# A change to a kernel

A Trainium2 kernel in raw Bass. Each change is traced through the code before it is run; then its result is given, and at the end why.

## The inputs

From the reference program:

~~~python
D_MODEL = 1024
BATCH = 1
SEQ = 256
DEPTH = 2
GRID_W = 64
CTX_LEN = 256
ROPE_THETA = 10000.0
NORM_EPS = 1e-6
SUBLN_EPS = 1e-5
LN_EPS = 1e-5
Q_BLOCK = 128
A_GROUPS = 8
A_WIDTH = D_MODEL // 2
A_GROUP_DIM = A_WIDTH // A_GROUPS
A_CHUNK = 128
B_HEADS = 4
B_HEAD_DIM = 64
B_V_DIM = 2 * B_HEAD_DIM
B_WIDTH = B_HEADS * B_V_DIM
B_QK = B_HEADS * 2 * B_HEAD_DIM
EVEN_IN = 3 * A_WIDTH + 2 * B_QK + 2 * B_WIDTH
EVEN_MIX = A_WIDTH + B_WIDTH
EVEN_SPLITS = (A_WIDTH, 2 * A_WIDTH, 3 * A_WIDTH, 3 * A_WIDTH + B_QK,
               3 * A_WIDTH + 2 * B_QK, 3 * A_WIDTH + 2 * B_QK + B_WIDTH)
C_HEADS = 8
C_NOPE = 128
C_ROPE = 64
C_V = 128
C_Q_RANK = 256
C_KV_RANK = 128
C_WIDTH = C_HEADS * C_V
ODD_IN = C_Q_RANK + C_KV_RANK + C_ROPE + C_WIDTH
ODD_SPLITS = (C_Q_RANK, C_Q_RANK + C_KV_RANK, C_Q_RANK + C_KV_RANK + C_ROPE)
N_EVEN = (DEPTH + 1) // 2
N_ODD = DEPTH // 2
F32 = jnp.float32
HEAD_DIM = 64
HEADS_A = 8
HEADS_B = 8
HEADS_C = 8
WIDTH = HEADS_A * HEAD_DIM
def setup_inputs(seed=0):
    out = dict(first_inputs(seed))
    for name, value in second_inputs(seed + 1).items():
        if name != "x":
            out[name + "_2"] = value
    return out
def setup_inputs(seed=0):
    import zlib
    import numpy as np
    out = dict(_drawn_inputs(seed))
    spreads = {}
    factors = {'norm_w': 8.0,
     'ada_b': 5.768,
     'a_bs': 8.0,
     'a_ln_w': 8.0,
     'a_ln_b': 8.0,
     'b_lq1': 8.0,
     'b_lk1': 4.053,
     'b_lq2': 189.136,
     'b_lk2': 8.0,
     'b_subln_w': 8.0,
     'c_q_norm_w': 8.0,
     'c_wq_b': 2.697,
     'c_kv_norm_w': 8.0,
     'final_w': 2.702,
     'norm_gain_2': 4.118,
     'forget_bias_2': 2.866}
    for name, (base, spread) in spreads.items():
        noise = np.random.default_rng([zlib.crc32(name.encode()), seed]).standard_normal(out[name].shape)
        drawn = base * np.exp(spread * noise) if base else spread * noise
        out[name] = __import__('jax').numpy.asarray(drawn.astype(out[name].dtype))
    for name, factor in factors.items():
        out[name] = (out[name] * factor).astype(out[name].dtype)
    return out
~~~

## The kernel

This version passes the check below. Parts that the changes do not touch are left out, as marked.

~~~python
from contextlib import ExitStack
import numpy as np
import concourse.bass as bass
import concourse.mybir as mybir
F32 = mybir.dt.float32
F32R = mybir.dt.float32r
I32 = mybir.dt.int32
ALU = mybir.AluOpType
ACT = mybir.ActivationFunctionType
AX_X = mybir.AxisListType.X
P = 128
D = 1024
KT = D // P
# ... lines 14 to 31 left out
N_SMALL = 64 + N_FEW
# ... lines 33 to 35 left out
LAYERS_2 = 2
# ... lines 37 to 46 left out
def constants():
    pos = np.arange(SEQ)
    half = B_HEAD_DIM // 2
    inv = np.float32(10000.0) ** (-np.arange(0, half, 2, dtype=np.float32) / np.float32(half))
    row = (pos // GRID_W).astype(np.float32)[:, None] * inv[None, :]
    col = (pos % GRID_W).astype(np.float32)[:, None] * inv[None, :]
# ... lines 53 to 56 left out
    ang2 = pos.astype(np.float32)[:, None] * inv2[None, :]
# ... lines 58 to 100 left out
C0, C1, C2 = len(L0_CHUNKS), len(L1_CHUNKS), len(B2_CHUNKS)
B1_CHUNKS = L0_CHUNKS + L1_CHUNKS
CB = C0 + C1
# ... lines 104 to 112 left out
RB = len(STREAM1)
POS_OF_CHUNK = {x[1]: r for r, x in enumerate(STREAM1) if x[0] == "w"}
# ... lines 115 to 125 left out
    if _c in ADA_OF_SLOT:
        G1.append(("adat", ADA_OF_SLOT[_c], "dve", None))
GB = len(G1)
G1_OF = {(k, i): g for g, (k, i, e, c) in enumerate(G1)}
G2 = [(k, i, e, c) for c, ch in enumerate(B2_CHUNKS) for k, i, e in chunk_groups(*ch)]
G2_OF = {(k, i): g for g, (k, i, e, c) in enumerate(G2)}
NG2 = len(G2)
def running(groups):
    count, out = {"act": 0, "dve": 0}, []
    for _, _, e, _ in groups:
        count[e] += 1
        out.append(count[e])
    return out, count
FREE1, FREED1 = running(G1)
FREE2, FREED2 = running(G2)
LAST_OF_CHUNK1 = {c: g for g, (_, _, _, c) in enumerate(G1)}
LAST_OF_CHUNK2 = {c: g for g, (_, _, _, c) in enumerate(G2)}
LAST_GROUP = [LAST_OF_CHUNK1[c] for c in range(CB)]
LAST_GROUP += [GB + lay * NG2 + LAST_OF_CHUNK2[c] for lay in range(LAYERS_2) for c in range(C2)]
NADA_SPLIT = 4
assert C2 % NRAW == 0 and C2 % NSPLIT == 0 and NG2 % NBANK == 0
AHEAD = 2
X_STAT = 5
X_TILES = {0: (0, 1, 2, 3), 1: (4, 5), 2: (6, 7)}
L0_IN, L0_DRAIN = 28, 2
L1_IN, L1_DRAIN = 18, 3
L0_UNITS = {15: [0], 16: [1]}
L0_UNITS.update({s: [2 * (s - 16), 2 * (s - 16) + 1] for s in range(17, 24)})
L1_UNITS = {9: [0], 10: [1], 11: [2, 3]}
L1_UNITS.update({s: [2 * (s - 12) + 4, 2 * (s - 12) + 5] for s in range(12, 18)})
def slot_units(table, u):
    return next(us for us in table.values() if u in us)
LN_STAT, LN_RSTD, LN_APPLY, MIX_SLOT, WS_SLOT = 6, 9, 10, 13, 9
HEAD_STAT = {23 + h: h for h in range(B_HEADS)}
HEAD_END = {24 + h: h for h in range(B_HEADS)}
L0_SPLITS = {25: [4], 26: [5, 0], 27: [6, 1], 28: [7, 2], 29: [3]}
MIX_ORDER = [i for s in sorted(L0_SPLITS) for i in L0_SPLITS[s]]
L1_SPLITS = {}
for _s, _us in L1_UNITS.items():
    for _u in _us:
        if _u % 2 == 1:
            L1_SPLITS.setdefault(_s + 3, []).append(_u // 2)
# ... lines 168 to 174 stand in the diff
TOPK_SLOT = 12
B2_IN, B2_DRAIN = C2 - KT, 2
MERGE_SLOT = {B2_CHUNKS.index(("branch", (2, mp))) + 2: [2 * mp, 2 * mp + 1] for mp in range(4)}
ROPES1, ROPES2 = 2 * B_HEADS + 1 + 4, 1 + 4 + 2 * 8
def h_rope_index(kind, pair):
    before = sum(BRANCH_ORDER[p // 4] != FORGET for p in range(pair))
    return 5 + 2 * before + (kind == "k")
def gate_slot(b, m):
    return 6 * (m // 2 % 2) + 2 * b + m % 2
def norm_tile(layer, v):
    return (v // 2, v % 2) if layer == 0 else (v % KT, v // KT)
def is_turned(chunk):
    return chunk[0] in ("av", "bv", "v")
def turns_block1():
    out = [(-1, ("vec", 0))] + [(-1, ("x", k)) for k in range(KT)]
    for s in range(L0_IN + L0_DRAIN):
        out += [(s, ("p", u)) for u in L0_UNITS.get(s - 1, [])]
        if s in HEAD_STAT:
            out.append((s, ("hs", HEAD_STAT[s])))
        if 1 <= s <= L0_IN and is_turned(L0_CHUNKS[s - 1]):
            out.append((s, L0_CHUNKS[s - 1]))
        if s == WS_SLOT:
            out += [(s, ("ws", 0)), (s, ("ws", 1))]
    for s in range(L1_IN + 1):
        out += [(s, ("p1", u)) for u in L1_UNITS.get(s - 1, [])]
        if s == CQ_STAT:
            out.append((s, ("qs", 0)))
        if s == KV_STAT:
            out.append((s, ("ks", 0)))
    return out
def turns_block2():
    out = []
    for s in range(B2_IN):
        if s == 0:
            out.append((s, ("misc", 0)))
        if s == 2:
            out.append((s, ("cq", 0)))
        if s - 1 in HEAD_SLOT_OF:
            out.append((s, ("p", HEAD_SLOT_OF[s - 1])))
        if s >= 1 and is_turned(B2_CHUNKS[s - 1]):
            out.append((s, B2_CHUNKS[s - 1]))
        u = HEAD_SLOT_OF.get(s + 1)
# ... lines 217 to 221 left out
TB, NT2 = len(TR1), len(TR2)
# ... lines 223 to 226 left out
assert NT2 % 2 == 0 and len(TR1_OF) == TB and len(TR2_OF) == NT2
def weight_source(t, name, i, layer=None):
    def cols(w, c0, n):
        return w.rearrange("(k p) m -> p k m", p=P)[:, :, c0:c0 + n]
    ew, ow = t["even_w_in"][0], t["odd_w_in"][0]
    even0 = {"au": 0, "av": 512, "az": 1024, "bq": 1536, "bk": 2048, "bv": 2560, "bz": 3072}
    if name in even0:
        return cols(ew, even0[name] + P * i, P)
    if name == "eout":
        return cols(t["even_w_out"][0], P * i, P)
    if name == "cq":
        return cols(ow, P * i, P)
    if name == "ckv":
        return cols(ow, C_Q_RANK, P)
    if name == "kr":
        return cols(ow, C_Q_RANK + C_KV_RANK, C_ROPE)
    if name == "cz":
        return cols(ow, C_Q_RANK + C_KV_RANK + C_ROPE + P * i, P)
    if name == "wkv":
        return cols(t["c_wkv_b"][0], WEL * i, WEL)
    if name == "wq":
        return cols(t["c_wq_b"][0], 2 * C_QH * i, 2 * C_QH)
    if name == "oout":
        return cols(t["odd_w_out"][0], P * i, P)
    if name == "branch":
        b, mp = i
        return cols(t["w_branch_2"][layer, BRANCH_ORDER[b]], 2 * P * mp, 2 * P)
    if name == "out":
        return cols(t["w_out_2"][layer], P * i, P)
    w = t["w_in_2"][layer]
    if name == "qi":
        return cols(w, IDX0 + P * i, P)
    if name == "misc":
        return cols(w, MISC0, N_SMALL)
    if name == "merge":
        b, m = i
        return cols(w, MERGE0 + BRANCH_ORDER[b] * D + P * m, P)
    b, pair = i // 4, i % 4
    return cols(w, (4 * BRANCH_ORDER[b] + "qkvg".index(name)) * WIDTH + P * pair, P)
# ... lines 266 to 275 left out
def build_program(nc, t, out):
    with ExitStack() as ctx:
# ... lines 278 to 365 left out
        fbias = sb("fbias", [P, LAYERS_2, HEADS])
        misc_raw = prob[:, :, :].rearrange("p a (k m) -> p (a k) m", m=P)[:, :, 0:N_SMALL]
        key_parts = [w[:, 3072:4096].rearrange("p (k a m) -> p k a m", k=KT, a=2) for w in (m_hi, m_lo)]
        few_parts = [sb("few_hi", [P, KT, N_FEW], F32R), sb("few_lo", [P, KT, N_FEW], F32R)]
        misc_split = [(misc_raw[:, :, 0:HEAD_DIM].rearrange("p k (a m) -> p k a m", a=1).broadcast_to([P, KT, 2, HEAD_DIM]),
                       *key_parts), (misc_raw[:, :, HEAD_DIM:N_SMALL], few_parts[0][:], few_parts[1][:])]
# ... lines 372 to 374 left out
        x_in, vec_in, ident_in, const_in, ws_in, ln_in, lam_in, misc_in, stored = (
            sem("x_in"), sem("vec_in"), sem("ident_in"), sem("const_in"), sem("ws_in"), sem("ln_in"), sem("lam_in"),
            sem("misc_in"), sem("stored"))
# ... lines 378 to 381 left out
        hi_done, lo_done = sem("hi_done"), sem("lo_done")
        proj_done = sem("proj_done")
        freed = {"act": sem("freed_act"), "dve": sem("freed_dve")}
        tr_done, tr_free = sem("tr_done"), sem("tr_free")
# ... lines 386 to 401 left out
        misc_hi, misc_lo, misc_mm, misc_set = sem("misc_hi"), sem("misc_lo"), sem("misc_mm"), sem("misc_set")
# ... lines 403 to 412 left out
        def pos(c, lay):
            return POS_OF_CHUNK[c] if lay is None else RB + lay * C2 + c
        def chunk_at(r):
            if r >= RB:
                return B2_CHUNKS[(r - RB) % C2][0]
            return "ada" if STREAM1[r][0] == "ada" else B1_CHUNKS[STREAM1[r][1]][0]
        def source_at(r):
            if r >= RB:
                return weight_source(t, *B2_CHUNKS[(r - RB) % C2], (r - RB) // C2)
            if STREAM1[r][0] == "w":
                return weight_source(t, *B1_CHUNKS[STREAM1[r][1]])
# ... lines 424 to 426 left out
        def slot_items(s):
            extra = [POS_OF_ADA[ADA_OF_SLOT[s]] + half for half in range(2)] if s in ADA_OF_SLOT else []
            return extra + ([POS_OF_CHUNK[s]] if s < CB else [])
# ... lines 430 to 445 left out
        def weight_number(r):
            return CB + r - RB if r >= RB else STREAM1[r][1]
# ... lines 448 to 477 left out
        def _(sp):
            sp.dma_start(const[:, K_ID:K_ID + P], t["consts"][:, K_ID:K_ID + P]).then_inc(ident_in, 16)
            for n in range(2):
                sp.dma_start(x_tok[:, n, :], t["x"][0, P * n:P * n + P, :]).then_inc(x_in, 16)
                sp.dma_start(x_tok[:, 2 + n, :], t["ctx"][0, P * n:P * n + P, :]).then_inc(x_in, 16)
            for c0, src in ((V_C, t["c"].rearrange("a (k p) -> (a k) p", p=P)),
                            (V_CCTX, t["c_ctx"].rearrange("(k p) -> k p", p=P)),
                            (V_NORM, t["norm_w"].rearrange("l (k p) -> (l k) p", p=P)),
                            (V_ADAB, t["ada_b"].rearrange("l (k p) -> (l k) p", p=P)),
                            (V_FINAL, t["final_w"].rearrange("(k p) -> k p", p=P)),
                            (V_GAIN2, t["norm_gain_2"].rearrange("l (k p) -> (l k) p", p=P)),
                            (V_FGAIN2, t["final_gain_2"].rearrange("(k p) -> k p", p=P)),
                            (V_SUBLN, t["b_subln_w"]),
                            (V_QN, t["c_q_norm_w"].rearrange("l (k p) -> (l k) p", p=P)),
                            (V_KVN, t["c_kv_norm_w"])):
                sp.dma_start(vec_rows[c0:c0 + src.shape[0], :], src).then_inc(vec_in, 16)
            def load_raw(r):
                if r >= NRAW:
                    sp.wait_ge(lo_done, r - NRAW + 1)
                src = source_at(r)
                dst = raw[:, r % NRAW, 0:flat_len(r)].rearrange("p (k m) -> p k m", k=src.shape[1])
                sp.dma_start(dst, src).then_inc(landed[r % NRAW], 16)
            for r in range(RB + LAYERS_2 * C2):
                load_raw(r)
                if r == 2 * ADA_FIRST + 2:
                    for a, b in ((0, K_ID), (K_ID + P, K_END)):
                        sp.dma_start(const[:, a:b], t["consts"][:, a:b]).then_inc(const_in, 16)
                    for j, name in enumerate(("b_lq1", "b_lk1", "b_lq2", "b_lk2")):
                        sp.dma_start(lamt[:, j, :], t[name].broadcast_to([P, B_HEAD_DIM])).then_inc(lam_in, 16)
                    for lay in range(LAYERS_2):
                        sp.dma_start(fbias[:, lay, :], t["forget_bias_2"][lay:lay + 1].broadcast_to([P, HEADS]))\
                            .then_inc(lam_in, 16)
                    sp.dma_start(lnw, t["a_ln_w"].broadcast_to([P, A_WIDTH])).then_inc(ln_in, 16)
                    sp.dma_start(lnb, t["a_ln_b"].broadcast_to([P, A_WIDTH])).then_inc(ln_in, 16)
                    by_half = t["a_bs"][0].rearrange("(m e) q -> e m q", e=2)
                    for e in range(2):
                        sp.dma_start(bias_s.rearrange("p (m q) -> p m q", m=4)[64 * e:64 * e + 64],
                                     by_half[e:e + 1].broadcast_to([64, 4, P])).then_inc(ln_in, 16)
                    sp.dma_start(ws_raw, t["a_ws"][0].rearrange("g p q -> p g q")).then_inc(ws_in, 16)
            for i in range(2):
                sp.wait_ge(y_out, 2 * i + 2)
                sp.dma_start(out[0, P * i:P * i + P, :], y_tok[:, i, :]).then_inc(stored, 16)
            sp.wait_ge(stored, 32)
        @block.gpsimd
        def _(pool):
            pool.memset(ones[:], 1.0).then_inc(ones_set, 1)
# ... lines 524 to 541 stand in the diff
            def after(ins):
                steps[0] += 1
                ins.then_inc(act_step, 1)
                act.wait_ge(act_step, steps[0])
            def split_hi(r):
                if r >= RB + LAYERS_2 * C2:
                    return
                act.wait_ge(landed[r % NRAW], 16 * (r // NRAW + 1))
                if chunk_at(r) == "ada":
                    if STREAM1[r][1] >= 2:
                        act.wait_ge(proj_done, G1_OF[("ada", STREAM1[r][1] - 2)] + 1)
                elif weight_number(r) >= NSPLIT:
                    act.wait_ge(proj_done, LAST_GROUP[weight_number(r) - NSPLIT] + 1)
                for src, hi, _ in split_pieces(r):
                    last = nc.scalar.activation(hi, src, ACT.Copy)
                last.then_inc(hi_done, 1)
            def rsqrt(use, n, count, eps):
                nc.scalar.activation(rs_v[:, 0:n], tr[:, use % 2, 0:n], ACT.Identity, bias=eps[:, 0:1],
                                     scale=1.0 / count).then_inc(tr_free, 1)
                act.wait_ge(tr_free, use + 1)
                after(nc.scalar.activation(rs[:, 0:n], rs_v[:, 0:n], ACT.Ln))
                nc.scalar.activation(rs[:, 0:n], rs[:, 0:n], ACT.Exp, scale=-0.5).then_inc(rs_raw, 1)
            def square(s, k, src, n):
                if k >= 2:
                    act.wait_ge(sq_added, (KT - 2) * s + max(1, k - 2))
                return nc.scalar.activation(scr[:, k % 2, 0:n], src, ACT.Square)
            def norm_hi(u, k, cols, shift):
                act.wait_ge(n_tmp, u + 1)
                if shift is None:
                    nc.scalar.activation(h_hi[:, k, cols], ntmp[:, u % 4, :], ACT.Copy).then_inc(n_hi, 1)
                else:
                    nc.scalar.activation(h_hi[:, k, cols], ntmp[:, u % 4, :], ACT.Identity,
                                         bias=shift).then_inc(n_hi, 1)
            def turned(use, dst, src):
                act.wait_ge(tr_done, use + 1)
                nc.scalar.activation(dst, src, ACT.Copy).then_inc(tr_free, 1)
            def misc_split_hi(lay):
                act.wait_ge(misc_in, 16 * (lay + 1))
                for src, hi, _ in misc_split:
                    last = nc.scalar.activation(hi, src, ACT.Copy)
                last.then_inc(misc_hi, 1)
            def ada_evacuate(q):
                g = G1_OF[("ada", q)]
# ... lines 585 to 595 left out
            for q in range(ADA_FIRST):
                for k in X_TILES.get(q, ()):
                    use = TR1_OF[("x", k)]
                    act.wait_ge(tr_done, use + 1)
# ... lines 600 to 613 left out
            def l0_turned(use):
# ... lines 615 to 626 left out
                else:
                    act.wait_ge(tr_done, use + 1)
# ... lines 629 to 669 left out
            def product_hi(i):
                n = MIX_ORDER.index(i)
# ... lines 672 to 674 left out
            for s in range(L0_IN + L0_DRAIN):
# ... lines 676 to 682 left out
                if s + 1 in HEAD_STAT:
                    h = HEAD_STAT[s + 1]
                    act.wait_ge(o_set, 4 * h + 4)
                    if h >= 2:
                        act.wait_ge(tr_done, TR1_OF[("hs", h - 2)] + 1)
# ... lines 688 to 704 left out
                if s < L0_IN:
                    for r in slot_items(s + AHEAD):
# ... lines 707 to 712 left out
            for m in range(KT + 1):
# ... lines 714 to 716 left out
                if m < KT:
                    split_hi(POS_OF_CHUNK[L0_IN + m] + AHEAD)
            split_hi(POS_OF_CHUNK[C0] + AHEAD)
# ... lines 720 to 723 left out
            def l1_turned(use):
# ... lines 725 to 729 left out
                else:
                    n, cnt = (TOK, C_KV_RANK) if kind == "ks" else (SEQ, C_Q_RANK)
                    act.wait_ge(tr_done, use + 1)
# ... lines 733 to 738 left out
            def l1_evacuate(c):
                for kind, i, _ in chunk_groups(*L1_CHUNKS[c]):
# ... lines 741 to 743 left out
                    if kind == "ckv":
                        act.wait_ge(tr_done, TR1_OF[("qs", 0)] + 1)
# ... lines 746 to 769 left out
            for s in range(L1_IN + L1_DRAIN):
                if 1 <= s < L1_FREE:
                    split_hi(POS_OF_CHUNK[C0 + s] + AHEAD)
                while n_turn < TB and TURNS1[n_turn][0] == s - 1 and TR1[n_turn][0] not in PROBS:
# ... lines 774 to 784 left out
                if 1 <= s <= L1_IN:
                    l1_evacuate(s - 1)
                while n_turn < TB and TURNS1[n_turn][0] == s and TR1[n_turn][0] in PROBS:
                    l1_turned(n_turn)
                    n_turn += 1
                if L1_FREE <= s < L1_IN:
                    split_hi(POS_OF_CHUNK[C0 + s] + AHEAD)
# ... lines 792 to 797 left out
            for m in range(KT + 1):
# ... lines 799 to 803 left out
                if m < KT:
                    split_hi(POS_OF_CHUNK[C0 + L1_IN + m] + AHEAD)
                if m == MISC_M:
                    misc_split_hi(0)
            for lay in range(LAYERS_2):
# ... lines 809 to 839 left out
                def h_turned(use):
                    kind, i = TR2[use]
                    at = TB + lay * NT2 + use
                    src = tr[:, (TB + use) % 2, :]
                    if kind == "misc":
# ... lines 845 to 863 left out
                for s in range(B2_IN + B2_DRAIN):
# ... lines 865 to 872 left out
                    if s >= 2 and s - 2 < C2 and s <= B2_IN + 1 and B2_CHUNKS[s - 2][0] == "g":
# ... lines 874 to 879 left out
                    if 1 <= s <= B2_IN:
                        h_evacuate(s - 1)
                    while n_turn2 < NT2 and TURNS2[n_turn2][0] == s and TR2[n_turn2][0] in PROBS:
                        h_turned(n_turn2)
                        n_turn2 += 1
                    if s == MISC_SLOT and lay + 1 < LAYERS_2:
                        misc_split_hi(lay + 1)
                    if s == 2:
                        act.wait_ge(fx_set, lay + 1)
                        after(nc.scalar.activation(lfa, lf, ACT.Abs))
                        after(nc.scalar.activation(lfa, lfa, ACT.Exp, scale=-1.0))
                        nc.scalar.activation(lfa, lfa, ACT.Ln, bias=ones[:, 0:1]).then_inc(fe_set, 1)
                    if s < B2_IN:
                        split_hi(pos(s, lay) + AHEAD)
                    if s in IDX_SLOT:
                        n = IDX_SLOT[s]
                        act.wait_ge(is_done, lay * HEADS + n + 1)
                        if n >= 2:
                            act.wait_ge(is_acc, lay * 16 + 2 * (n - 1))
                        nc.scalar.activation(relu[:, n % 2, :], sc[:, n % 2, 0:384], ACT.Relu).then_inc(is_relu, 1)
                    u = HEAD_SLOT_OF.get(s)
                    if u is not None:
                        if u >= 2:
                            act.wait_ge(tr_done, TB + lay * NT2 + TR2_OF[("p", u - 2)] + 1)
                        for i, (a, b) in enumerate(((0, 128), (128, 384))):
                            act.wait_ge(neg_set, lay * 48 + 2 * u + i + 1)
                            col = 2 * (u % 4) + i
                            nc.scalar.activation(expd[:, u % 2, a:b], neg_s[:, u % 2, a:b], ACT.Exp, scale=-1.0,
                                                 bias=small[:, col:col + 1], accum_out=small[:, 8 + col:9 + col])\
                                .then_inc(exp2_set, 1)
                for m in range(KT + 1):
                    if m >= 1:
                        act.wait_ge(*freed_at(G2_OF[("out", m - 1)], lay))
                        square(3 + lay, m - 1, x_t[:, m - 1, LAT], SEQ).then_inc(sq_done, 1)
                    if m < KT:
                        split_hi(pos(B2_IN + m, lay) + AHEAD)
            for n in range(4):
                act.wait_ge(y_turned, n + 1)
                nc.scalar.activation(y_tok[:, n // 2, 512 * (n % 2):512 * (n % 2) + 512], tr[:, n % 2, :], ACT.Copy)\
                    .then_inc(y_out, 1)
        @block.vector
        def _(dve):
            steps = [0]
            def after(ins):
                steps[0] += 1
# ... lines 925 to 930 stand in the diff
                last.then_inc(lo_done, 1)
            refined, rotations = [0], [0]
            def add_square(s, k, n):
                dve.wait_ge(sq_done, KT * s + k + 1)
                if k in (0, KT - 1):
                    return
                if k == 1 and rotations[0]:
                    dve.wait_ge(rope_out, rotations[0])
                if k >= 2:
                    dve.wait_ge(sq_added, (KT - 2) * s + k - 1)
                nc.vector.tensor_tensor(rs_t[:, 0:n], scr[:, 0, 0:n] if k == 1 else rs_t[:, 0:n], scr[:, k % 2, 0:n], ALU.add)\
                    .then_inc(sq_added, 1)
            def newton(y, term, v):
                after(nc.vector.scalar_tensor_tensor(term, y, -0.5, y, ALU.mult, ALU.mult))
                after(nc.vector.tensor_tensor(term, term, v, ALU.mult))
                return nc.vector.scalar_tensor_tensor(y, term, 1.5, y, ALU.add, ALU.mult)
            def column_rsqrt(y, v, term):
                after(nc.vector.tensor_scalar(term.bitcast(I32), v.bitcast(I32), 1, None, ALU.arith_shift_right))
                after(nc.vector.tensor_scalar(y.bitcast(I32), term.bitcast(I32), -1.0, float(0x5f3759df), ALU.mult, ALU.add))
                after(newton(y, term, v))
                after(newton(y, term, v))
                return newton(y, term, v)
            def norm_rsqrt(s, nt):
                v, term, y = col[:, 0, 0:nt], col[:, 1, 0:nt], col[:, 2, 0:nt]
                dve.wait_ge(stat_mm, s + 1)
                after(nc.vector.tensor_scalar(v, ac[:, 0:nt], 1.0 / D, NORM_EPS, ALU.mult, ALU.add))
                column_rsqrt(y, v, term).then_inc(col_set, 1)
            def two_norms_rsqrt(s, nt):
                v, term, y = col[:, 0, 0:nt], col[:, 1, 0:nt], col[:, 2, 0:nt]
                dve.wait_ge(stat_mm, s + 1)
                after(nc.vector.tensor_scalar(v, ac[:, 0:nt], 1.0 / D, NORM_EPS, ALU.mult, ALU.add))
                after(column_rsqrt(y, v, term))
                after(nc.vector.scalar_tensor_tensor(v, ac[:, nt:2 * nt], 1.0 / D, y, ALU.mult, ALU.mult))
                after(nc.vector.tensor_tensor(v, v, y, ALU.mult))
                after(nc.vector.tensor_scalar(v, v, NORM_EPS, None, ALU.add))
                y2 = col[:, 2, nt:2 * nt]
                after(column_rsqrt(y2, v, term))
                nc.vector.tensor_tensor(y2, y2, y, ALU.mult).then_inc(col_set, 1)
            def refine_rsqrt(n, signal, value):
                refined[0] += 1
                if rotations[0]:
                    dve.wait_ge(rope_out, rotations[0])
                dve.wait_ge(rs_raw, refined[0])
# ... lines 974 to 996 left out
            def misc_split_lo(lay):
# ... lines 998 to 1000 left out
                last.then_inc(misc_lo, 1)
# ... lines 1002 to 1033 left out
            for q in range(ADA_FIRST):
                for k in X_TILES.get(q, ()):
                    add_square(0, k, TOK)
                if q == 0:
                    for r in range(NADA_SPLIT):
                        split_lo(r)
                if q == X_STAT + 1:
                    norm_rsqrt(0, 4)
                for r in startup_items(q):
                    split_lo(r)
# ... lines 1044 to 1046 left out
            dve.wait_ge(lam_in, 16 * (4 + LAYERS_2))
# ... lines 1048 to 1061 left out
            def product_place(i):
                n = MIX_ORDER.index(i)
# ... lines 1064 to 1086 left out
            def l0_normalise(u):
# ... lines 1088 to 1091 left out
                dve.wait_ge(tr_done, TR1_OF[("p", u - 2)] + 1 if u >= 2 else TR1_OF[("ws", 1)] + 1)
# ... lines 1093 to 1097 left out
            def product_lo(i):
                n = MIX_ORDER.index(i)
# ... lines 1100 to 1110 left out
            for s in range(L0_IN + L0_DRAIN):
# ... lines 1112 to 1149 left out
                if s < L0_IN - AHEAD:
                    for r in slot_items(s + AHEAD):
                        split_lo(r)
# ... lines 1153 to 1179 left out
            for s in range(L1_IN + L1_DRAIN):
                if s == KV_STAT + 1:
                    refine_rsqrt(TOK, lat_rs, 2)
                    nc.vector.scalar_tensor_tensor(ntmp[:, 0:2, :].rearrange("p a n -> p (a n)"), ckv_o,
                                                   vec[:, V_KVN:V_KVN + 1], rs[:, :], ALU.mult, ALU.mult).then_inc(lat_tmp, 1)
                if s == KV_STAT + 2:
                    dve.wait_ge(lat_hi, 2)
                    nc.vector.tensor_tensor(kvn_lo, ntmp[:, 0:2, :].rearrange("p a n -> p (a n)"), kvn_hi.bitcast(F32),
                                            ALU.subtract).then_inc(lat_lo, 1)
                if s == CQ_STAT + 1:
                    refine_rsqrt(SEQ, lat_rs, 1)
                    for k in range(2):
                        nc.vector.scalar_tensor_tensor(ntmp[:, 2 + k, :], cq_o[:, k, :], vec[:, V_QN + k:V_QN + k + 1],
                                                       rs[:, LAT], ALU.mult, ALU.mult).then_inc(lat_tmp, 1)
                if s == CQ_STAT + 2:
                    dve.wait_ge(lat_hi, 1)
                    nc.vector.tensor_tensor(cqn_lo, ntmp[:, 2:4, :], cqn_hi.bitcast(F32), ALU.subtract).then_inc(lat_lo, 1)
                for h in L1_SPLITS.get(s, []):
                    dve.wait_ge(m_hi_set, 8 + h + 1)
                    cols = slice(SEQ * h, SEQ * h + SEQ)
                    nc.vector.tensor_tensor(m_lo[:, cols], prod_o[:, h % 2, :], m_hi[:, cols].bitcast(F32), ALU.subtract)\
                        .then_inc(m_lo_set, 1)
                for u in L1_UNITS.get(s, []):
                    n = 32 + u
                    dve.wait_ge(sc_done, n + 1)
                    nc.vector.tensor_reduce(small[:, n % 8:n % 8 + 1], sc[:, u % 2, :], AX_X, ALU.max, negate=True)\
                        .then_inc(max_set, 1)
                if 1 <= s <= L1_IN:
                    l1_evacuate(s - 1)
                for u in L1_UNITS.get(s - 2, []):
                    h, i = u // 2, u % 2
                    dve.wait_ge(pv_done, 16 + slot_units(L1_UNITS, u)[-1] + 1)
                    nc.vector.scalar_tensor_tensor(prod_o[:, h % 2, P * i:P * i + P], ac[:, P * (u % 4):P * (u % 4) + P], 0.5,
                                                   x_t[:, h, SEQ + P * i:SEQ + P * i + P], ALU.mult, ALU.mult).then_inc(pr_set, 1)
                for u in L1_UNITS.get(s, []):
                    j = (32 + u) % 8
                    dve.wait_ge(exp_set, 32 + u + 1)
                    if u >= 2:
                        dve.wait_ge(tr_done, TR1_OF[("p1", u - 2)] + 1)
                    after(nc.vector.reciprocal(small[:, 16 + j:17 + j], small[:, 8 + j:9 + j]))
                    nc.vector.tensor_scalar(prob[:, u % 2, :], expd[:, u % 2, :], small[:, 16 + j:17 + j], None, ALU.mult)\
                        .then_inc(prob_set, 1)
            for m in range(KT + 1):
                if m >= 1:
                    g = G1_OF[("oout", m - 1)]
                    proj_ready(dve, g, None)
                    nc.vector.scalar_tensor_tensor(x_t[:, m - 1, LAT], bank(g)[:, LAT], mod[:, 1, 2 * KT + m - 1, 0:1],
# ... lines 1227 to 1232 stand in the diff
            after(nc.vector.tensor_tensor(gain2_0[:], vec[:, V_FINAL:V_FINAL + KT], vec[:, V_GAIN2:V_GAIN2 + KT], ALU.mult))
            two_norms_rsqrt(2, 2)
            tile_cols = ((0, 128), (128, 384))
            for lay in range(LAYERS_2):
                masks = (mask[:, P:SEQ], mask)
                def h_rotate(i, g, dst):
                    if g is None:
                        dve.wait_ge(misc_set, 2 * lay + 1)
                    else:
                        dve.wait_ge(*freed_at(g, lay))
                    rotate(rope[:, i % 2, :], dst, pr_cos, pr_sin, PR_SHUFFLE)
                def h_evacuate(c):
                    for kind, i, _ in chunk_groups(*B2_CHUNKS[c]):
                        g = G2_OF[(kind, i)]
                        if kind == "qi":
                            h_rotate(1 + i, g, qi_h[:, i, :])
                        elif kind in ("q", "k") and BRANCH_ORDER[i // 4] != FORGET:
                            h_rotate(h_rope_index(kind, i), g, (q_h if kind == "q" else k_h)[:, i % NQK, :])
                        elif kind == "g":
                            proj_ready(dve, g, lay)
                            dve.wait_ge(tanh_set, 16 + lay * NTRIP + i + 1)
                            a, b = ntmp[:, 2 * (i % 2), :], ntmp[:, 2 * (i % 2) + 1, :]
                            nc.vector.scalar_tensor_tensor(a, tanh[:, i % 2, 0:SEQ], 1.0, bank(g)[:, 0:SEQ], ALU.add,
                                                           ALU.mult).then_inc(freed["dve"], 1)
                            dve.wait_ge(*freed_at(g, lay))
                            dve.wait_ge(o2_set, lay * NTRIP + i + 1)
                            nc.vector.scalar_tensor_tensor(b, a, 0.5, o_h[:, i, :], ALU.mult, ALU.mult).then_inc(og_set, 1)
                        elif kind == "y":
                            b, m = i
                            proj_ready(dve, g, lay)
                            dve.wait_ge(*freed_at(G2_OF[("merge", i)], lay))
                            dst = acc_h[:, m % 2, :] if b == 0 else ntmp[:, m % 2, :]
                            if b == 0 and m >= 2:
                                dve.wait_ge(mg_lo, lay * KT + m - 1)
                            nc.vector.scalar_tensor_tensor(dst, gate_h[:, gate_slot(b, m), :], 1.0, bank(g)[:, 0:SEQ], ALU.add,
                                                           ALU.mult).then_inc(freed["dve"], 1)
                            if b:
                                dve.wait_ge(*freed_at(g, lay))
                                add = nc.vector.tensor_tensor(acc_h[:, m % 2, :], acc_h[:, m % 2, :], dst, ALU.add)
                                if b == 2:
                                    add.then_inc(mg_set, 1)
                                else:
# ... lines 1275 to 1297 left out
                def head_scores(u):
                    branch = BRANCH_ORDER[u // 8]
                    if branch == FORGET:
                        dve.wait_ge(tr_free, TB + lay * NT2 + TR2_OF[("cum", u)] + 1)
# ... lines 1302 to 1324 left out
                for k in range(KT + 1):
                    u = 4 * KT + lay * KT + k
                    if k < KT:
                        norm_tmp(u, k, LAT, gains[:, k:k + 1], slice(0, SEQ) if lay else slice(SEQ, TOK))
                    if k >= 1:
                        norm_lo(u - 1, k - 1, LAT, None)
                if lay == 0:
                    for k in range(KT):
                        nc.vector.scalar_tensor_tensor(x_t[:, k, LAT], x_t[:, k, LAT], vec[:, V_FINAL + k:V_FINAL + k + 1],
                                                       sc[:, 0, 0:SEQ], ALU.mult, ALU.mult).then_inc(x_set, 1)
                h_rotate(0, None, ki_h)
                for s in range(B2_IN + B2_DRAIN):
                    if 2 <= s <= B2_IN + 1 and B2_CHUNKS[s - 2][0] == "g":
                        i = B2_CHUNKS[s - 2][1]
                        dve.wait_ge(g_hi_set, lay * NTRIP + i + 1)
                        nc.vector.tensor_tensor(g_lo[:, i, :], ntmp[:, 2 * (i % 2) + 1, :], g_hi[:, i, :].bitcast(F32),
                                                ALU.subtract).then_inc(g_lo_set, 1)
                    for m in MERGE_SLOT.get(s, []):
                        dve.wait_ge(mg_hi, lay * KT + m + 1)
                        nc.vector.scalar_tensor_tensor(h_lo[:, m, CTX], acc_h[:, m % 2, :], 0.5, h_hi[:, m, CTX].bitcast(F32),
                                                       ALU.mult, ALU.subtract).then_inc(mg_lo, 1)
                    u = HEAD_SLOT_OF.get(s)
                    if u is not None:
                        head_scores(u)
                    if 1 <= s <= B2_IN:
                        h_evacuate(s - 1)
                    if s == 1:
                        dve.wait_ge(tr_free, TB + lay * NT2 + TR2_OF[("misc", 0)] + 1)
                        nc.vector.tensor_tensor(lf, wf[:, :, 8:16],
                                                fbias[:, lay:lay + 1, :].broadcast_to([P, 2, HEADS]), ALU.add).then_inc(fx_set, 1)
                        after(nc.vector.tensor_scalar(wf[:, :, 0:8], wf[:, :, 0:8], IDX_SCALE, None, ALU.mult))
                    if s == 2:
                        dve.wait_ge(fe_set, lay + 1)
                        after(nc.vector.scalar_tensor_tensor(lf, lf, 0.0, lfa, ALU.min, ALU.subtract))
                        nc.vector.tensor_scalar(neg_lf, lf, -1.0, None, ALU.mult).then_inc(lf_set, 1)
                    if s == MISC_SLOT and lay + 1 < LAYERS_2:
                        misc_split_lo(lay + 1)
                    if s in IDX_SLOT:
                        index_add(IDX_SLOT[s])
                    if TOPK_SLOT <= s < TOPK_SLOT + TOPK // 8:
                        select_round(s - TOPK_SLOT)
                    if s == TOPK_SLOT + TOPK // 8:
# ... lines 1367 to 1377 stand in the diff
            for k in range(KT):
                nc.vector.scalar_tensor_tensor(x_t[:, k, LAT], x_t[:, k, LAT], vec[:, V_FGAIN2 + k:V_FGAIN2 + k + 1],
                                               sc[:, 0, 0:SEQ], ALU.mult, ALU.mult).then_inc(y_set, 1)
        @block.tensor
        def _(pe):
            def turn_bank(use):
                if use >= 2:
                    pe.wait_ge(tr_free, use - 1)
            def products(dst, term, first, final):
                lh, ll, rh, rl = term
                nc.tensor.matmul(dst, lh, rh, start=first, stop=False)
                nc.tensor.matmul(dst, lh, rl, start=False, stop=False)
                return nc.tensor.matmul(dst, ll, rh, start=False, stop=final)
            def chunk_terms(kind, i, c, lay):
                wh, wl = split_views(pos(c, lay))
                kt = wh.shape[1]
                if kind in ("av", "au", "bv", "bq", "bk", "az", "bz", "ckv", "kr"):
                    return [(wh[:, k, :], wl[:, k, :], h_hi[:, k, :], h_lo[:, k, :]) for k in range(kt)], TOK
                if kind in ("cq", "cz", "qi", "q", "k", "v", "g", "merge"):
                    return [(wh[:, k, :], wl[:, k, :], h_hi[:, k, LAT], h_lo[:, k, LAT]) for k in range(kt)], SEQ
                if kind == "eout":
                    return [(wh[:, k, :], wl[:, k, :], m_hi[:, TOK * k:TOK * k + TOK], m_lo[:, TOK * k:TOK * k + TOK])
                            for k in range(kt)], TOK
                if kind == "oout":
                    return [(wh[:, k, :], wl[:, k, :], m_hi[:, SEQ * k:SEQ * k + SEQ], m_lo[:, SEQ * k:SEQ * k + SEQ])
                            for k in range(kt)], SEQ
                if kind == "kn":
                    a = slice(P * (i % 4), P * (i % 4) + P)
                    return [(wh[:, 0, a], wl[:, 0, a], kvn_hi, kvn_lo)], TOK
                if kind == "vm":
                    a = slice(P * i[1], P * i[1] + P)
                    return [(kvn_hi[:, a], kvn_lo[:, a], wh[:, 0, TOK:2 * TOK], wl[:, 0, TOK:2 * TOK])], TOK
                if kind == "qn":
                    a = slice(P * (i % 2), P * (i % 2) + P)
                    return [(wh[:, k, a], wl[:, k, a], cqn_hi[:, k, :], cqn_lo[:, k, :]) for k in range(kt)], SEQ
                if kind == "qr":
                    a = slice(2 * P, 3 * P)
                    return [(wh[:, k, a], wl[:, k, a], cqn_hi[:, k, :], cqn_lo[:, k, :]) for k in range(kt)], SEQ
                if kind == "y":
                    a = slice(P * (i[1] % 2), P * (i[1] % 2) + P)
                    return [(wh[:, k, a], wl[:, k, a], g_hi[:, 4 * i[0] + k, :], g_lo[:, 4 * i[0] + k, :]) for k in range(kt)], SEQ
                return [(wh[:, k, :], wl[:, k, :], h_hi[:, k, CTX], h_lo[:, k, CTX]) for k in range(kt)], SEQ
            def project(c, lay=None, part=(0.0, 1.0), moving=None, order=range(KT)):
                chunks = B1_CHUNKS if lay is None else B2_CHUNKS
                of = G1_OF if lay is None else G2_OF
                if part[0] == 0:
                    pe.wait_ge(lo_done, pos(c, lay) + 1)
# ... lines 1425 to 1438 left out
            def condition(q):
                g, r = G1_OF[("ada", q)], POS_OF_ADA[q]
                group_bank_free(pe, g, None)
                for half in range(2):
                    pe.wait_ge(lo_done, r + half + 1)
# ... lines 1444 to 1475 left out
            nc.tensor.transpose(tr[:, 0, 0:V_END], vec_rows[0:V_END, :], const[0:V_END, K_ID:K_ID + V_END]).then_inc(tr_done, 1)
            pe.wait_ge(ones_set, 1)
            pe.wait_ge(x_in, 16 * 4)
            for q in range(ADA_FIRST + 1):
                for k in X_TILES.get(q, ()):
# ... lines 1481 to 1484 left out
                    last.then_inc(tr_done, 1)
# ... lines 1486 to 1509 left out
            def turn_probs(use, ready, src, nk):
# ... lines 1511 to 1514 left out
                last.then_inc(tr_done, 1)
# ... lines 1516 to 1527 left out
            for s in range(L0_IN + L0_DRAIN):
# ... lines 1529 to 1546 left out
                if s in HEAD_STAT:
# ... lines 1548 to 1551 left out
                    nc.tensor.matmul(tr[:, use % 2, :], ones[:], scr[:, h % 2, :], start=True, stop=True).then_inc(tr_done, 1)
# ... lines 1553 to 1565 left out
                if 1 <= s <= L0_IN and is_turned(L0_CHUNKS[s - 1]):
# ... lines 1567 to 1572 left out
                    last.then_inc(tr_done, 1)
                if s == WS_SLOT:
                    pe.wait_ge(ws_in, 16)
                    for i in range(2):
# ... lines 1577 to 1580 left out
                        last.then_inc(tr_done, 1)
            early, ready = 5 / KT, (m_lo_set, lambda k: MIX_ORDER.index(k) + 1)
# ... lines 1583 to 1607 left out
            for s in range(L1_IN + L1_DRAIN):
# ... lines 1609 to 1612 left out
                if s < L1_IN:
# ... lines 1614 to 1624 left out
                    project(C0 + s, moving=ready, part=(0.0, split))
                if s in (KV_STAT, CQ_STAT):
                    use = TR1_OF[("ks" if s == KV_STAT else "qs", 0)]
                    turn_bank(use)
                    if s == KV_STAT:
                        pe.wait_ge(lat_sq, 3)
                        nc.tensor.matmul(tr[:, use % 2, :], ones[:], scr[:, 0, :], start=True, stop=True).then_inc(tr_done, 1)
                    else:
                        pe.wait_ge(lat_sq, 2)
                        nc.tensor.matmul(tr[:, use % 2, 0:SEQ], ones[:], scr[:, 0, 0:SEQ], start=True, stop=False)
                        nc.tensor.matmul(tr[:, use % 2, 0:SEQ], ones[:], scr[:, 1, 0:SEQ], start=False, stop=True)\
                            .then_inc(tr_done, 1)
                if s in (CQ_STAT, KV_STAT):
                    project(C0 + s, moving=ready, part=(0.5, 1.0))
                for u in L1_UNITS.get(s - 1, []):
                    l1_values(u)
            for m in range(KT):
                project(C0 + L1_IN + m, moving=(m_lo_set, lambda k: 8 + k + 1) if m == 0 else None)
            sum_squares(2, 4)
            spread(2, 4)
            for lay in range(LAYERS_2):
                def turn2_bank(use):
                    if use >= 2:
                        pe.wait_ge(tr_free, TB + lay * NT2 + use - 1)
                    return tr[:, (TB + use) % 2, :]
# ... lines 1650 to 1671 left out
                def head_values(u):
                    pair, e = u // 2, u % 2
                    pe.wait_ge(tr_free, TB + lay * NT2 + TR2_OF[("p", u)] + 1)
# ... lines 1675 to 1681 left out
                pe.wait_ge(misc_lo, lay + 1)
# ... lines 1683 to 1693 left out
                for s in range(B2_IN + B2_DRAIN):
# ... lines 1695 to 1700 left out
                    if v is not None:
# ... lines 1702 to 1705 left out
                        last.then_inc(tr_done, 1)
                    if s < B2_IN:
                        kind, i = B2_CHUNKS[s]
                        project(s, lay, moving=(g_lo_set, lambda k: lay * NTRIP + 4 * i[0] + k + 1) if kind == "branch" else None)
                    if s == 0:
                        bank_t = turn2_bank(TR2_OF[("misc", 0)])
# ... lines 1712 to 1715 left out
                        last.then_inc(tr_done, 1)
                    if s == 2:
# ... lines 1718 to 1721 left out
                        nc.tensor.matmul(bank_t[:, 8:16], cum[:, 0:P], lf[:, 1, :], start=False, stop=True).then_inc(tr_done, 1)
# ... lines 1723 to 1725 left out
                    if 1 <= s <= B2_IN and is_turned(B2_CHUNKS[s - 1]):
# ... lines 1727 to 1731 left out
                        last.then_inc(tr_done, 1)
                    v = HEAD_SLOT_OF.get(s + 1)
                    if v is not None and BRANCH_ORDER[v // 8] == FORGET:
# ... lines 1735 to 1739 left out
                        last.then_inc(tr_done, 1)
                for m in range(KT):
                    project(B2_IN + m, lay, moving=(mg_lo, lambda k: lay * KT + k + 1) if m == 0 else None)
# ... lines 1743 to 1774 left out
~~~

## The check

Each version is built for the chip and then run in the instruction-level simulator with its race detector on. The run must end, and the outputs must be finite and agree with the reference within bounds. A version can fail by a data race, a semaphore race, a deadlock, NaN or inf, wrong values, a read of memory that it has not written, or a refusal by the build. The simulator fills memory that was never written with NaN and refuses most reads of bytes that still belong to an earlier tile. The race detector takes semaphore waits and drains, with what follows from them, as order. Queue order serves between TensorE's matmuls and transposes, except in the row-tile case below; on another engine it does not order a compute instruction's write after an earlier compute instruction's read, whatever the distance. It also counts as data races, when nothing orders them, two engines on one PSUM bank and 32-partition quadrant, reads included; two matmuls from different row tiles of one tiling mode into one bank and quadrant; and two Pool instructions in which different Q7 cores both read or both write the same 16 partitions, the cores being counted from each operand's start partition. A wait on an engine's compute instruction covers its earlier compute instructions. Most reads of SBUF or PSUM bytes last written under another tensor's name are refused, padding included.

## Change 1, to the kernel above

~~~diff
--- before.py
+++ after.py
@@ -168,7 +168,7 @@
 L1_FREE = L1_CHUNKS.index(("wkv", 0)) + 1
 CQ_STAT, KV_STAT = 2, 3
 POOL_LO = POS_OF_CHUNK[L0_IN]
-MISC_LOADS = (POS_OF_CHUNK[C0 + L1_IN + 1], RB + 1)
+MISC_LOAD_0 = POS_OF_CHUNK[C0 + L1_IN + 1]
 MISC_M, MISC_SLOT = 4, 40
 IDX_SLOT = {3 + n: n for n in range(HEADS)}
 HEAD_SLOT_OF = {11 + 3 * (u // 2) + u % 2: u for u in range(2 * NTRIP)}
@@ -524,18 +524,17 @@
             pool.memset(eps_rms[:], NORM_EPS).then_inc(eps_set, 1)
             pool.memset(eps_ln[:], LN_EPS).then_inc(eps_set, 1)
             pool.wait_ge(lo_done, POOL_LO)
-            for r in range(POOL_LO, RB + LAYERS_2 * C2):
-                if r in MISC_LOADS:
-                    lay = MISC_LOADS.index(r)
-                    if lay == 0:
-                        pool.wait_ge(tr_done, TB)
-                    else:
-                        pool.wait_ge(misc_lo, lay)
-                    pool.dma_start(misc_raw, weight_source(t, "misc", 0, lay)).then_inc(misc_in, 16)
+            for r in range(POOL_LO, RB):
+                if r == MISC_LOAD_0:
+                    pool.wait_ge(tr_done, TB)
+                    pool.dma_start(misc_raw, weight_source(t, "misc", 0, 0)).then_inc(misc_in, 16)
                 pool.wait_ge(hi_done, r + 1)
                 for src, hi, lo in split_pieces(r):
                     last = nc.gpsimd.tensor_tensor(lo, src, hi.bitcast(F32), ALU.subtract)
                 last.then_inc(lo_done, 1)
+            for lay in range(1, LAYERS_2):
+                pool.wait_ge(misc_lo, lay)
+                pool.dma_start(misc_raw, weight_source(t, "misc", 0, lay)).then_inc(misc_in, 16)
         @block.scalar
         def _(act):
             steps = [0]
@@ -925,6 +924,10 @@
                 ins.then_inc(dve_step, 1)
                 dve.wait_ge(dve_step, steps[0])
             def split_lo(r):
+                if r >= RB + LAYERS_2 * C2:
+                    return
+                if r == RB:
+                    dve.wait_ge(lo_done, RB)
                 dve.wait_ge(hi_done, r + 1)
                 for src, hi, lo in split_pieces(r):
                     last = nc.vector.tensor_tensor(lo, src, hi.bitcast(F32), ALU.subtract)
@@ -1227,6 +1230,8 @@
                                                    x_t[:, m - 1, LAT], ALU.mult, ALU.add).then_inc(freed["dve"], 1)
                 if m >= 2:
                     add_square(2, m - 2, TOK)
+                if KT - AHEAD <= m < KT:
+                    split_lo(RB + m - (KT - AHEAD))
                 if m == MISC_M:
                     misc_split_lo(0)
             add_square(2, KT - 1, TOK)
@@ -1367,11 +1372,15 @@
                         selection()
                     if u is not None:
                         head_normalise(u)
+                    if s < B2_IN:
+                        split_lo(pos(s, lay) + AHEAD)
                 for m in range(KT + 1):
                     if m >= 1:
                         h_evacuate(B2_IN + m - 1)
                     if m >= 2:
                         add_square(3 + lay, m - 2, SEQ)
+                    if m < KT:
+                        split_lo(pos(B2_IN + m, lay) + AHEAD)
                 add_square(3 + lay, KT - 1, SEQ)
             norm_rsqrt(2 + LAYERS_2, 2)
             dve.wait_ge(rs_set, 3 + LAYERS_2)
~~~

### Trace

1. The hunks in order.
   - Constants: `MISC_LOADS` becomes the scalar `MISC_LOAD_0`, the position of chunk `C0 + L1_IN + 1`.
   - Pool block: the lo split now stops at `RB`. Load 0 of `misc_raw` stays inside the loop, and load 1 moves behind the loop, after a wait on `misc_lo`.
   - `split_lo` on VectorE: gains a guard for `r >= RB + LAYERS_2 * C2`, and a wait `lo_done >= RB` when `r == RB`.
   - Tail of block 1 on VectorE: `split_lo(RB + m - 6)` for m = 6 and 7.
   - Block 2 on VectorE: `split_lo(pos(s, lay) + AHEAD)` at the end of each slot s < `B2_IN`, and `split_lo(pos(B2_IN + m, lay) + AHEAD)` for m < 8.
   - Touched: the raw slots, the hi/lo split slots, `misc_raw` (a view of `prob`), `lo_done`, `hi_done`, `misc_lo`, `misc_in`. No PSUM bank and no allocation.

2. Is each r split exactly once and in order? Pool covers `POOL_LO` to `RB-1`. VectorE takes RB at m=6 and RB+1 at m=7. With lay=0, `pos(0,0)+2 = RB+2`, `pos(1,0)+2 = RB+3`, and s=`B2_IN-1` gives `RB+B2_IN+1`. The out loop at m=0 gives `RB+B2_IN+2`. With `B2_IN = C2-8`, m=7 gives `RB+C2+1`. Layer 1 at s=0 continues with `RB+C2+2`. In the last out loop m=5 gives `RB+2*C2-1`, while m=6 and m=7 meet the guard. The sequence has no hole and no repeat, so `lo_done` still equals the number of finished items.

3. Can `lo_done` be met by mixed increments? Pool starts after `pool.wait_ge(lo_done, POOL_LO)`, which needs every early VectorE increment. VectorE returns with `if r == RB: dve.wait_ge(lo_done, RB)`, which needs Pool's last increment. VectorE's first later increment makes `RB+1`. Thus any value up to RB comes before the handover and any value above it from VectorE. SP's `wait_ge(lo_done, r - NRAW + 1)` and PE's `wait_ge(lo_done, pos(c, lay) + 1)` each name one item. The handover wait closes the semaphore race.

4. Are the split's bytes ordered? VectorE reads raw and hi after `dve.wait_ge(hi_done, r + 1)`. ScalarE incremented that only after `landed` and `proj_done` for the previous user of the split slot, so the raw DMA has landed and PE has finished with old hi and lo. PE had itself waited `lo_done` for that old item, which orders the old Pool write before its read and therefore before the VectorE overwrite. Raw reuse by SP waits for `lo_done` of the item NRAW back. ScalarE's next hi write to the slot waits on PE, which waited on this item's `lo_done`. The final piece carries the increment and covers the earlier pieces. Every read-after-write and write-after-read pair has a semaphore chain.

5. Is the instruction legal on its new engine? It is the same SBUF `tensor_tensor` subtraction into `lo` that VectorE already runs in `split_lo` for early items. The `split_pieces` body is left out, but Pool took these same operands and could have no PSUM among them. The Trainium skill page on VectorE gives fp32 compute inside, so the lo value remains src minus hi.

6. Does VectorE block itself at the block 1 tail? `split_lo(RB)` at m=6 needs `hi_done >= RB+1`. ScalarE issues `split_hi(POS_OF_CHUNK[C0 + L1_IN + m] + AHEAD)`. The eight output chunks match that prefetch, so m=6 names RB and m=7 names RB+1. Before it, ScalarE's m=6 needs `freed` for oout 5 and its square 5. VectorE's own m=6 evacuates oout 5 before splitting. Square k=5 waits `sq_added >= 12+3`, which the add of k=3 at VectorE m=5 supplies. The wait for `lo_done` RB needs Pool's RB-1, whose hi comes at ScalarE m=5. At m=7 the same pattern moves on by one. No edge reaches a later VectorE iteration.

7. Could load 0 hold Pool back and close a cycle? It waits `tr_done >= TB`, that is all block 1 turns, finished before the output chunks. Its position is RB-7 under the count above. `misc_split_lo(0)` at m=4 precedes VectorE's first new wait, and ScalarE does `misc_split_hi(0)` at its m=4. Pool can then go on to RB-1.

8. Block 2, first slot: VectorE s=0 waits for `hi_done` RB+3. ScalarE's s=0 split needs raw RB+2 and an old projection. SP's requirement for raw is below RB+2 even with a small NRAW. PE's `project(0)` needs `lo_done` RB+1, given in the block 1 tail, and h_lo, written by VectorE before the slot loop. Nothing waits on VectorE's s=1.

9. A middle slot, s=20: ScalarE's split of item 22 comes after its evacuation of chunk 19 and before its exponential. VectorE does head scores, evacuation of 19, any top-k work and `head_normalise`, then the split. ScalarE's exponential waits `neg_set`, whose producer precedes the split. Does PE need something from VectorE beyond this split? `project(20)` needs item 20's lo, made at the end of slot 18, and banks that earlier evacuations free. Items for `project(21)` were ready at slot 19. The new wait therefore points only to same-slot or earlier work in the printed lines. Parts of `h_turned` and `head_scores` are left out.

10. Out loop, m=3: VectorE evacuates out 2, adds square 1, then waits for the hi of chunk `B2_IN+5`. ScalarE at m=3 waits for `freed` of out 2, already signalled, squares it, then splits. At m=8 neither engine splits. The loop drains.

11. Did load 1 lose an order it needed? It formerly stood behind Pool's item RB and now only behind RB-1 and `misc_lo >= 1`. The bytes are `misc_raw`, which load 0 had overwritten, so older `prob` users are already ordered by `tr_done` TB. The readers of load 0 are `misc_split_hi(0)` and `misc_split_lo(0)`; the second increments `misc_lo` and subtracts the hi parts. Its wait on `misc_hi` falls in left-out lines. The old load had `misc_lo` for the VectorE reader, and hi is required by the subtraction itself. `misc_lo` cannot reach 2 before load 1 lands, as split 1 needs `misc_in` 32. The 16 and 32 levels stay separate.

12. Could load 1 now arrive late? Layer 1 misc is split at slot 40, and Pool reaches the DMA with no wait on layer 0 slots. ScalarE's `misc_in >= 32` there can be met. Later slots of layer 0 saw the DMA at nearly the same time before, so its target's lifetime is unchanged in kind.

13. Weighing: the riskiest new access is VectorE's lo write into a slot that Pool filled and PE read. It is closed by `hi_done`, behind `proj_done`, behind `lo_done`. The main risk left is a cycle through left-out waits in block 2, yet every printed edge points backwards. The forecast is that the version passes.

Verdict before the run: it passes the check (chance of passing: 88 in 100).

### Result

The version passed the check. It also gave the right result on a Trainium2 chip.

## Why change 1 passed

A near version deadlocked:

~~~text
DeadlockException: Deadlock detected!
simulate(): machine quiescent with 7 timeline(s) still parked — deadlock:
  Core 0: ACT waits for DVE, DVE waits for ACT.
  Core 0: ACT is stuck at I-2713 (Activation, kernel.py:566): sq_added (Sem131) is 18 and must be >= 19. DVE I-5850 (TensorTensor, kernel.py:944) would add 1, but comes 2 instructions after I-5847, where DVE is stuck; 11 more instructions would add to it.
  Core 0: DVE is stuck at I-5847 (TensorTensor, kernel.py:933): hi_done (Sem122) is 203 and must be >= 204. ACT I-2716 (Activation, kernel.py:555) would add 1, but comes 2 instructions after I-2713, where ACT is stuck; 98 more instructions would add to it.
[cut]
~~~

From that version to this one:

~~~diff
--- before.py
+++ after.py
@@ -1229,8 +1229,8 @@
                     nc.vector.scalar_tensor_tensor(x_t[:, m - 1, LAT], bank(g)[:, LAT], mod[:, 1, 2 * KT + m - 1, 0:1],
                                                    x_t[:, m - 1, LAT], ALU.mult, ALU.add).then_inc(freed["dve"], 1)
-                if m >= KT - AHEAD and m < KT:
-                    split_lo(RB + m - (KT - AHEAD))
                 if m >= 2:
                     add_square(2, m - 2, TOK)
+                if KT - AHEAD <= m < KT:
+                    split_lo(RB + m - (KT - AHEAD))
                 if m == MISC_M:
                     misc_split_lo(0)
@@ -1378,8 +1378,8 @@
                     if m >= 1:
                         h_evacuate(B2_IN + m - 1)
+                    if m >= 2:
+                        add_square(3 + lay, m - 2, SEQ)
                     if m < KT:
                         split_lo(pos(B2_IN + m, lay) + AHEAD)
-                    if m >= 2:
-                        add_square(3 + lay, m - 2, SEQ)
                 add_square(3 + lay, KT - 1, SEQ)
             norm_rsqrt(2 + LAYERS_2, 2)
~~~

The riskiest place is m=3 of the out loop in block 2, layer 0. ScalarE's `square(3, 2, ...)` overwrites `scr[:, 0, ...]`, so it waits for `sq_added` >= 6*3 + max(1, 0) = 19. Only `add_square(3, 1, SEQ)` brings that, and VectorE runs it at m=3. ScalarE's `split_hi` for m=3 follows the square, and VectorE's `split_lo` for m=3 waits for its `hi_done`. The passing version puts `add_square(3 + lay, m - 2, SEQ)` before `split_lo(pos(B2_IN + m, lay) + AHEAD)`. Of ScalarE's squares the add needs only those up to square 1, issued at ScalarE's m=2; its other wait, `rope_out` for the rotations counted so far, is for earlier work, so 19 arrives.

The near version has the split first. Its message shows this cycle: ACT at `sq_added` 18 of 19, DVE at `hi_done` 203 of 204, and the adding I-5850 behind the stuck I-5847. The rule comes from the code, that each engine's later increment lies behind its stuck wait, and the message confirms it.

The block 1 reorder is not the fault. At m=6, square 5 needs 12+3=15, which the add of square 3 gave at m=5. At m=7, square 6 needs 16, given at m=6. Either order would serve there.

The trace in hindsight. The forecast was right. Step 10 decided the case only in part: it has VectorE add square 1 before it waits for the hi, which is the protecting order, but it lists ScalarE's `freed` wait and omits `sq_added` >= 19. Step 6 did test a `sq_added` wait, correctly as 12+3, at a place where both orders work. Steps 2, 3 and 4 close the numbering, the handover and the slot reuse. Steps 9, 11 and 12 leaned on left-out lines for head work, `misc_hi` and the life of `prob`; step 8 guessed the raw depth and that nothing waits on slot 1. The pass settles those doubts for the check, and the correct chip run shows no harm there.

To carry over. When work with a cross-engine wait is inserted into an in-order engine's loop, check on the first trips which increments stand behind it in the same trip and whether the other engine needs one before its own signal. A `max(1, k - 2)` makes the first waiting trip tighter than later ones, so test k=2 as well as the tail.
